# A change to a kernel

A Trainium2 kernel in Tile. Each change is traced through the code before it is run; then its result is given, and at the end why.

## The inputs

From the reference program:

~~~python
D_MODEL = 1024
BATCH = 1
SEQ = 512
DEPTH = 2
CHUNK = 64
Q_BLOCK = 128
N_MIXERS = 2
ATTN_HEADS = 8
ATTN_HEAD_DIM = 64
ATTN_WIDTH = ATTN_HEADS * 2 * ATTN_HEAD_DIM
ROPE_DIM = ATTN_HEAD_DIM // 4
ROPE_THETA = 500000.0
CONV_WIDTH = 3
CONV_CH = D_MODEL
D_FF = -(-8 * D_MODEL // (3 * 256)) * 256
ALPHA = (2 * DEPTH) ** 0.25
BETA = (8 * DEPTH) ** -0.25
N_ATTN_LAYERS = (DEPTH + 1) // 2
N_CONV_LAYERS = DEPTH // 2
LN_EPS = 1e-5
NEG_INF = -1e30
kernel_name = "hybrid_diffattn_shortconv_deepnorm"
_drawn_inputs = setup_inputs
def setup_inputs(seed: int = 0) -> dict:
    key = jax.random.key(seed)
    ks = jax.random.split(key, 18)
    f32 = jnp.float32
    def nrm(k, shape, scale):
        return jax.random.normal(k, shape, f32) * scale
    NA, NC, Dh = N_ATTN_LAYERS, N_CONV_LAYERS, ATTN_HEAD_DIM
    return {
        'x': nrm(ks[0], (BATCH, SEQ, D_MODEL), 1.0),
        'attn_w_qkv': nrm(ks[1], (NA, D_MODEL, 3 * ATTN_WIDTH), D_MODEL ** -0.5),
        'attn_w_o': nrm(ks[2], (NA, ATTN_WIDTH, D_MODEL), ATTN_WIDTH ** -0.5 * BETA),
        'attn_lambda_q1': nrm(ks[3], (NA, Dh), 0.1),
        'attn_lambda_k1': nrm(ks[4], (NA, Dh), 0.1),
        'attn_lambda_q2': nrm(ks[5], (NA, Dh), 0.1),
        'attn_lambda_k2': nrm(ks[6], (NA, Dh), 0.1),
        'attn_subln_g': 1.0 + nrm(ks[7], (NA, 2 * Dh), 0.02),
        'conv_w_in': nrm(ks[8], (NC, D_MODEL, 3 * CONV_CH), D_MODEL ** -0.5),
        'conv_w': nrm(ks[9], (NC, CONV_WIDTH, CONV_CH), CONV_WIDTH ** -0.5),
        'conv_w_out': nrm(ks[10], (NC, CONV_CH, D_MODEL), CONV_CH ** -0.5 * BETA),
        'ffn_w_gate': nrm(ks[11], (DEPTH, D_MODEL, D_FF), D_MODEL ** -0.5),
        'ffn_w_up': nrm(ks[12], (DEPTH, D_MODEL, D_FF), D_MODEL ** -0.5),
        'ffn_w_down': nrm(ks[13], (DEPTH, D_FF, D_MODEL), D_FF ** -0.5 * BETA),
        'ln1_g': 1.0 + nrm(ks[14], (DEPTH, D_MODEL), 0.02),
        'ln1_b': nrm(ks[15], (DEPTH, D_MODEL), 0.02),
        'ln2_g': 1.0 + nrm(ks[16], (DEPTH, D_MODEL), 0.02),
        'ln2_b': nrm(ks[17], (DEPTH, D_MODEL), 0.02),
    }
def setup_inputs(seed=0):
    import zlib
    import numpy as np
    out = dict(_drawn_inputs(seed))
    spreads = {}
    factors = {'attn_lambda_q1': 6.489,
     'attn_lambda_k1': 4.713,
     'attn_lambda_q2': 8.0,
     'attn_subln_g': 8.0}
    for name, (base, spread) in spreads.items():
        noise = np.random.default_rng([zlib.crc32(name.encode()), seed]).standard_normal(out[name].shape)
        drawn = base * np.exp(spread * noise) if base else spread * noise
        out[name] = __import__('jax').numpy.asarray(drawn.astype(out[name].dtype))
    for name, factor in factors.items():
        out[name] = (out[name] * factor).astype(out[name].dtype)
    return out
~~~

## The kernel

This version passes the check below.

~~~python
import math
from contextlib import ExitStack
import numpy as np
import concourse.bass as bass
import concourse.tile as tile
from concourse import mybir
from concourse._compat import with_exitstack
from concourse.masks import make_identity
F32 = mybir.dt.float32
F32R = mybir.dt.float32r
AF = mybir.ActivationFunctionType
ALU = mybir.AluOpType
AX = mybir.AxisListType
P = 128
S = 512
D = 1024
H = 8
DH = 64
DFF = 2816
NT = S // P
KD = D // P
KF = DFF // P
ALPHA = 4.0 ** 0.25
EPS = 1e-5
LAM0 = 0.8 - 0.6 * math.exp(-0.3 * 0)
NEG = -1e30
DOWN_GROUPS = (2, 4, 4, 4, 4, 4)
PROJ_GROUPS = (4, 4)
@with_exitstack
def trunk(ctx: ExitStack, tc: tile.TileContext, t: dict):
    nc = tc.nc
    const = ctx.enter_context(tc.tile_pool(name="const", bufs=1))
    act = ctx.enter_context(tc.tile_pool(name="act", bufs=1))
    wpool = ctx.enter_context(tc.tile_pool(name="wpool", bufs=2))
    work = ctx.enter_context(tc.tile_pool(name="work", bufs=2))
    small = ctx.enter_context(tc.tile_pool(name="small", bufs=6))
    psum = ctx.enter_context(tc.tile_pool(name="psum", bufs=8, space=bass.MemoryType.PSUM))
    def bank(name):
        return psum.tile([P, 512], F32, tag="ps", name=name)
    def split(hi, lo, src, scale=None):
        if scale is None:
            nc.scalar.copy(hi, src)
            nc.vector.tensor_tensor(lo, src, hi.bitcast(F32), op=ALU.subtract)
        else:
            nc.scalar.activation(hi, src, AF.Copy, scale=scale)
            nc.vector.scalar_tensor_tensor(
                lo, src, scale, hi.bitcast(F32), op0=ALU.mult, op1=ALU.subtract
            )
    def weights(src, k, n, name):
        raw = wpool.tile([P, k, n], F32, tag="raw", name=f"raw_{name}")
        nc.sync.dma_start(raw, src)
        hi = wpool.tile([P, k, n], F32R, tag="whi", name=f"whi_{name}")
        lo = wpool.tile([P, k, n], F32R, tag="wlo", name=f"wlo_{name}")
        split(hi, lo, raw)
        return hi, lo
    def mm3(out, lhs, rhs, first, last):
        (lh, ll), (rh, rl) = lhs, rhs
        nc.tensor.matmul(out, lh, rh, start=first, stop=False)
        nc.tensor.matmul(out, lh, rl, start=False, stop=False)
        nc.tensor.matmul(out, ll, rh, start=False, stop=last)
    ident = const.tile([P, P], F32, name="ident")
    make_identity(nc, ident)
    mhalf = const.tile([P, 4], F32, name="mhalf")
    nc.gpsimd.memset(mhalf, -0.5)
    def rsqrt(out, in_):
        nc.gpsimd.tensor_tensor(out, in_, mhalf[:, : out.shape[-1]], op=ALU.pow)
    res = act.tile([P, NT, D], F32, name="res")
    def new_xT(name):
        hi = act.tile([P, KD, S], F32R, tag="xT_hi", name=f"{name}_hi")
        lo = act.tile([P, KD, S], F32R, tag="xT_lo", name=f"{name}_lo")
        return hi, lo
    def load_norm(g, b, name):
        gt = work.tile([P, D], F32, tag="ln_g", name=f"g_{name}", bufs=1)
        bt = work.tile([P, D], F32, tag="ln_b", name=f"b_{name}", bufs=1)
        nc.sync.dma_start(gt, g.partition_broadcast(P))
        nc.sync.dma_start(bt, b.partition_broadcast(P))
        return gt, bt
    def norm_tile(tt, stats, gb, xT, out, name):
        g, b = gb
        r = res[:, tt, :]
        mv = small.tile([P, 2], F32, tag="mv", name=f"mv_{name}_{tt}")
        nc.vector.bn_aggr(mv, stats)
        ve = small.tile([P, 1], F32, tag="ve", name=f"ve_{name}_{tt}")
        nc.vector.tensor_scalar_add(ve, mv[:, 1:2], EPS)
        rstd = small.tile([P, 1], F32, tag="rstd", name=f"rstd_{name}_{tt}")
        rsqrt(rstd, ve)
        nc.vector.scalar_tensor_tensor(r, r, mv[:, 0:1], g, op0=ALU.subtract, op1=ALU.mult)
        for hf in range(2):
            sl = slice(hf * 512, (hf + 1) * 512)
            nc.vector.scalar_tensor_tensor(
                r[:, sl], r[:, sl], rstd, b[:, sl], op0=ALU.mult, op1=ALU.add
            )
            if out is not None:
                nc.sync.dma_start(out[tt * P : (tt + 1) * P, sl], r[:, sl])
                continue
            tp = bank(f"tp_{name}_{tt}_{hf}")
            for j in range(4):
                nc.tensor.transpose(
                    tp[:, j * P : (j + 1) * P], r[:, hf * 512 + j * P : hf * 512 + (j + 1) * P], ident
                )
            ks = slice(hf * 4, hf * 4 + 4)
            ts = slice(tt * P, (tt + 1) * P)
            split(xT[0][:, ks, ts], xT[1][:, ks, ts], tp.rearrange("p (k q) -> p k q", k=4))
    def project_norm(lhs, w, groups, gb, xT, out, name):
        offs = [sum(groups[:i]) for i in range(len(groups))]
        kt_all = sum(groups)
        tail = len(groups) - 2
        stats = [
            small.tile([P, 2, 6], F32, tag="stats", name=f"st_{name}_{tt}") for tt in range(NT)
        ]
        def lhs_of(k, tt):
            ts = slice(tt * P, (tt + 1) * P)
            return lhs[0][:, k, ts], lhs[1][:, k, ts]
        for hf in range(2):
            sl = slice(hf * 512, (hf + 1) * 512)
            ps = [bank(f"o_{name}_{hf}_{tt}") for tt in range(NT)]
            wt = []
            for gi, n in enumerate(groups):
                wg = weights(w[:, hf, offs[gi] : offs[gi] + n, :], n, 512, f"{name}_{hf}_{gi}")
                wt.append(wg)
                if hf == 1 and gi >= tail:
                    continue
                for j in range(n):
                    k = offs[gi] + j
                    for tt in range(NT):
                        mm3(ps[tt], lhs_of(k, tt), (wg[0][:, j, :], wg[1][:, j, :]),
                            k == 0, k == kt_all - 1)
            for tt in range(NT):
                if hf == 1:
                    for gi in range(tail, len(groups)):
                        for j in range(groups[gi]):
                            k = offs[gi] + j
                            mm3(ps[tt], lhs_of(k, tt), (wt[gi][0][:, j, :], wt[gi][1][:, j, :]),
                                k == 0, k == kt_all - 1)
                r = res[:, tt, sl]
                nc.vector.scalar_tensor_tensor(r, r, ALPHA, ps[tt], op0=ALU.mult, op1=ALU.add)
                nc.vector.bn_stats(stats[tt][:, hf, :], r)
                if hf == 1:
                    norm_tile(tt, stats[tt], gb, xT, out, name)
    xT = new_xT("x0")
    with ExitStack() as actx:
        attn = actx.enter_context(tc.tile_pool(name="attn", bufs=1))
        ahead = actx.enter_context(tc.tile_pool(name="ahead", bufs=2))
        v_sb = attn.tile([P, NT, D], F32, name="v_sb")
        oT = (
            attn.tile([P, H, S], F32R, name="oT_hi"),
            attn.tile([P, H, S], F32R, name="oT_lo"),
        )
        tabs = attn.tile([P, 4, S], F32, name="tabs")
        lam4 = attn.tile([P, 4, DH], F32, name="lam4")
        gsub = attn.tile([P, 1], F32, name="gsub")
        for k in range(KD):
            raw = ahead.tile([P, S], F32, tag="sw", name=f"xraw_{k}")
            nc.sync.dma_start(raw, t["xT"][:, k, :])
            split(xT[0][:, k, :], xT[1][:, k, :], raw)
        for ch in range(2):
            ps = [bank(f"v_{ch}_{tt}") for tt in range(NT)]
            for kg in range(4):
                wg = weights(t["wv"][:, ch, 2 * kg : 2 * kg + 2, :], 2, 512, f"v{ch}_{kg}")
                for j in range(2):
                    k = 2 * kg + j
                    for tt in range(NT):
                        ts = slice(tt * P, (tt + 1) * P)
                        mm3(ps[tt], (xT[0][:, k, ts], xT[1][:, k, ts]),
                            (wg[0][:, j, :], wg[1][:, j, :]), k == 0, k == KD - 1)
            for tt in range(NT):
                nc.scalar.copy(v_sb[:, tt, ch * 512 : (ch + 1) * 512], ps[tt])
        nc.sync.dma_start(tabs, t["rope"])
        nc.sync.dma_start(lam4, t["lam"].partition_broadcast(P))
        nc.sync.dma_start(gsub, t["subg"])
        nc.sync.dma_start(res, t["x"].rearrange("(t p) d -> p t d", p=P))
        nc.vector.tensor_scalar_mul(gsub, gsub, 1.0 - LAM0)
        ldot = attn.tile([P, 2], F32, name="ldot")
        lprod = attn.tile([P, 2, DH], F32, name="lprod")
        nc.vector.tensor_tensor(lprod, lam4[:, 0::2, :], lam4[:, 1::2, :], op=ALU.mult)
        nc.vector.reduce_sum(ldot, lprod, axis=AX.X)
        nc.scalar.activation(ldot, ldot, AF.Exp)
        nlam = attn.tile([P, 1], F32, name="nlam")
        nc.vector.tensor_tensor(nlam, ldot[:, 1:2], ldot[:, 0:1], op=ALU.subtract)
        nc.vector.tensor_scalar_add(nlam, nlam, -LAM0)
        swap = [i + 8 if i < 8 else i - 8 if i < 16 else i for i in range(32)]
        def project_qk(h):
            wg = weights(t["wqk"][h], KD, 256, f"qk{h}")
            out = []
            for i, nm in enumerate("qk"):
                ps = bank(f"{nm}_{h}")
                for k in range(KD):
                    cs = slice(i * P, (i + 1) * P)
                    mm3(ps, (wg[0][:, k, cs], wg[1][:, k, cs]),
                        (xT[0][:, k, :], xT[1][:, k, :]), k == 0, k == KD - 1)
                sw = ahead.tile([P, S], F32, tag="sw", name=f"sw_{nm}{h}")
                nc.vector.stream_shuffle(sw, ps, swap)
                rot = ahead.tile([P, S], F32, tag=f"rot{nm}", name=f"rot_{nm}{h}")
                nc.vector.tensor_tensor(rot, ps, tabs[:, 2 * i, :], op=ALU.mult)
                nc.gpsimd.tensor_tensor(sw, sw, tabs[:, 2 * i + 1, :], op=ALU.mult)
                nc.vector.tensor_tensor(rot, rot, sw, op=ALU.add)
                hi = ahead.tile([P, S], F32R, tag=f"hi{nm}", name=f"hi_{nm}{h}")
                lo = ahead.tile([P, S], F32R, tag=f"lo{nm}", name=f"lo_{nm}{h}")
                split(hi, lo, rot)
                out.append((rot, hi, lo))
            return out
        def scores(h, qk):
            (q, q_hi, q_lo), (k, k_hi, k_lo) = qk
            maps = []
            for qt in range(NT):
                n = (qt + 1) * P
                qs = slice(qt * P, (qt + 1) * P)
                ps = [bank(f"s_{h}_{qt}_{c}") for c in range(2)]
                rows = [slice(c * DH, (c + 1) * DH) for c in range(2)]
                if qt == 0:
                    for c in range(2):
                        nc.tensor.matmul(ps[c][:, :n], q[rows[c], qs], k[rows[c], :n], start=True, stop=True)
                else:
                    for step, (a, b) in enumerate(((q_hi, k_hi), (q_hi, k_lo), (q_lo, k_hi))):
                        for c in range(2):
                            nc.tensor.matmul(ps[c][:, :n], a[rows[c], qs], b[rows[c], :n],
                                             start=step == 0, stop=step == 2)
                pr = []
                for c in range(2):
                    nc.vector.memset(ps[c][:DH, n - DH : n], NEG)
                    nm = small.tile([P, 1], F32, tag="nm", name=f"nm_{h}_{qt}_{c}")
                    nc.vector.tensor_reduce(nm, ps[c][:, :n], axis=AX.X, op=ALU.max, negate=True)
                    pc = ahead.tile([P, S], F32, tag=f"p{c}", name=f"p_{h}_{qt}_{c}")
                    sm = small.tile([P, 1], F32, tag="sm", name=f"sm_{h}_{qt}_{c}")
                    nc.scalar.activation(pc[:, :n], ps[c][:, :n], AF.Exp, bias=nm, accum_out=sm)
                    rs = small.tile([P, 1], F32, tag=f"rs{c}", name=f"rs_{h}_{qt}_{c}")
                    nc.vector.reciprocal(rs, sm)
                    pr.append((pc, rs))
                (p0, r0), (p1, r1) = pr
                nc.vector.tensor_scalar(p1[:, :n], p1[:, :n], r1, nlam, op0=ALU.mult, op1=ALU.mult)
                am = ahead.tile([P, S], F32, tag="am", name=f"am_{h}_{qt}", bufs=4)
                nc.vector.scalar_tensor_tensor(am[:, :n], p0[:, :n], r0, p1[:, :n], op0=ALU.mult, op1=ALU.add)
                maps.append(am)
            return maps
        def values(h, maps):
            hs = slice(h * P, (h + 1) * P)
            ops = bank(f"o_{h}")
            for qt in range(NT):
                n = (qt + 1) * P
                tp = bank(f"aT_{h}_{qt}")
                for kb in range(qt + 1):
                    nc.tensor.transpose(tp[:, kb * P : (kb + 1) * P], maps[qt][:, kb * P : (kb + 1) * P], ident)
                aT = ahead.tile([P, S], F32, tag="aT", name=f"aTs_{h}_{qt}")
                if qt % 2:
                    nc.vector.tensor_copy(aT[:, :n], tp[:, :n])
                else:
                    nc.scalar.copy(aT[:, :n], tp[:, :n])
                for kb in range(qt + 1):
                    nc.tensor.matmul(ops[:, qt * P : (qt + 1) * P], aT[:, kb * P : (kb + 1) * P],
                                     v_sb[:, kb, hs], start=kb == 0, stop=kb == qt)
            sq = ahead.tile([P, S], F32, tag="sq", name=f"sq_{h}", bufs=1)
            nc.scalar.activation(sq, ops, AF.Square)
            ms = small.tile([P, NT], F32, tag="ms", name=f"ms_{h}")
            nc.vector.reduce_sum(ms, sq.rearrange("p (t e) -> p t e", t=NT), axis=AX.X)
            nc.vector.tensor_scalar(ms, ms, 1.0 / P, EPS, op0=ALU.mult, op1=ALU.add)
            rr = small.tile([P, NT], F32, tag="rr", name=f"rr_{h}")
            rsqrt(rr, ms)
            on = ahead.tile([P, NT, P], F32, tag="on", name=f"on_{h}", bufs=1)
            nc.vector.tensor_tensor(on, ops.rearrange("p (t e) -> p t e", t=NT),
                                    rr.unsqueeze(2).broadcast_to([P, NT, P]), op=ALU.mult)
            tp = bank(f"oT_{h}")
            for qt in range(NT):
                nc.tensor.transpose(tp[:, qt * P : (qt + 1) * P], on[:, qt, :], ident)
            split(oT[0][:, h, :], oT[1][:, h, :], tp, scale=gsub)
        qk = {}
        maps = {}
        for h in range(H + 2):
            if h < H:
                qk[h] = project_qk(h)
            if 0 <= h - 1 < H:
                maps[h - 1] = scores(h - 1, qk.pop(h - 1))
            if 0 <= h - 2 < H:
                values(h - 2, maps.pop(h - 2))
        gb = load_norm(t["ln1_g"][0:1, :], t["ln1_b"][0:1, :], "a0")
        xT1 = new_xT("x1")
        project_norm(oT, t["wo"], PROJ_GROUPS, gb, xT1, None, "wo")
    def swiglu(i, xT, xT_next, out):
        with ExitStack() as fctx:
            ffn = fctx.enter_context(tc.tile_pool(name=f"ffn{i}", bufs=1))
            fwork = fctx.enter_context(tc.tile_pool(name=f"fwork{i}", bufs=2))
            hT = (
                ffn.tile([P, KF, S], F32R, name=f"hT_hi{i}"),
                ffn.tile([P, KF, S], F32R, name=f"hT_lo{i}"),
            )
            def part(ps, wg, ts):
                for j in range(2):
                    cs = slice(j * P, (j + 1) * P)
                    for k in range(KD):
                        mm3(ps[j][:, ts], (wg[0][:, k, cs], wg[1][:, k, cs]),
                            (xT[0][:, k, ts], xT[1][:, k, ts]), k == 0, k == KD - 1)
            def finish(ft, ps):
                sg = fwork.tile([P, S], F32, tag="sg", name=f"sg{i}_{ft}")
                nc.scalar.activation(sg, ps[0], AF.Silu)
                nc.vector.tensor_tensor(sg, sg, ps[1], op=ALU.mult)
                split(hT[0][:, ft, :], hT[1][:, ft, :], sg)
            lead = 2
            wgs, pss = [], []
            for ft in range(lead):
                wgs.append(weights(t["wgu"][i, ft], KD, 256, f"gu{i}_{ft}"))
                pss.append([bank(f"gu{i}_{ft}_{j}") for j in range(2)])
                part(pss[ft], wgs[ft], slice(0, 256))
            for ft in range(lead):
                part(pss[ft], wgs[ft], slice(256, 512))
                finish(ft, pss[ft])
            for ft in range(lead, KF):
                wg = weights(t["wgu"][i, ft], KD, 256, f"gu{i}_{ft}")
                ps = [bank(f"gu{i}_{ft}_{j}") for j in range(2)]
                part(ps, wg, slice(0, S))
                finish(ft, ps)
            gb = load_norm(t["ln2_g"][i : i + 1, :], t["ln2_b"][i : i + 1, :], f"f{i}")
            project_norm(hT, t["wdn"][i], DOWN_GROUPS, gb, xT_next, out, f"dn{i}")
    xT2 = new_xT("x2")
    swiglu(0, xT1, xT2, None)
    with ExitStack() as cctx:
        cv = cctx.enter_context(tc.tile_pool(name="cv", bufs=1))
        cwork = cctx.enter_context(tc.tile_pool(name="cwork", bufs=2))
        zT = (
            cv.tile([P, KD, S], F32R, name="zT_hi"),
            cv.tile([P, KD, S], F32R, name="zT_lo"),
        )
        wc = cv.tile([P, KD, 3], F32, name="wc")
        nc.sync.dma_start(wc, t["wconv"])
        def cweights(ct):
            return [weights(t["win"][ct][:, 4 * g : 4 * g + 4, :], 4, 384, f"in{ct}_{g}") for g in range(2)]
        def cpart(ps, wgs, ts):
            for k in range(KD):
                wg, j = wgs[k // 4], k % 4
                for i in range(3):
                    cs = slice(i * P, (i + 1) * P)
                    mm3(ps[i][:, ts], (wg[0][:, j, cs], wg[1][:, j, cs]),
                        (xT2[0][:, k, ts], xT2[1][:, k, ts]), k == 0, k == KD - 1)
        def cfinish(ct, ps):
            cg = cwork.tile([P, S], F32, tag="cg", name=f"cg_{ct}")
            nc.scalar.copy(cg, ps[1])
            u = cwork.tile([P, S + 2], F32, tag="u", name=f"u_{ct}")
            nc.gpsimd.memset(u[:, 0:2], 0.0)
            nc.vector.tensor_tensor(u[:, 2:], cg, ps[2], op=ALU.mult)
            y = cwork.tile([P, S], F32, tag="y", name=f"y_{ct}")
            nc.scalar.activation(y, u[:, 0:S], AF.Copy, scale=wc[:, ct, 0:1])
            for j in (1, 2):
                nc.vector.scalar_tensor_tensor(y, u[:, j : j + S], wc[:, ct, j : j + 1], y,
                                               op0=ALU.mult, op1=ALU.add)
            nc.vector.tensor_tensor(y, y, ps[0], op=ALU.mult)
            split(zT[0][:, ct, :], zT[1][:, ct, :], y)
        w0 = cweights(0)
        ps0 = [bank(f"in0_{i}") for i in range(3)]
        cpart(ps0, w0, slice(0, 256))
        cpart(ps0, w0, slice(256, 512))
        cfinish(0, ps0)
        for ct in range(1, KD):
            w = cweights(ct)
            ps = [bank(f"in{ct}_{i}") for i in range(3)]
            cpart(ps, w, slice(0, S))
            cfinish(ct, ps)
        gb = load_norm(t["ln1_g"][1:2, :], t["ln1_b"][1:2, :], "c1")
        xT3 = new_xT("x3")
        project_norm(zT, t["wco"], PROJ_GROUPS, gb, xT3, None, "wco")
    swiglu(1, xT3, None, t["out"])
def _rope():
    pos = np.arange(S, dtype=np.float32)
    inv = np.float32(500000.0) ** (-np.arange(0, 16, 2, dtype=np.float32) / np.float32(16))
    ang = (pos[:, None] * inv[None, :].astype(np.float32)).astype(np.float32)
    cos, sin = np.cos(ang).T, np.sin(ang).T
    c = np.ones((64, S), np.float32)
    s = np.zeros((64, S), np.float32)
    c[:8], c[8:16] = cos, cos
    s[:8], s[8:16] = -sin, sin
    c, s = np.concatenate([c, c]), np.concatenate([s, s])
    k = np.float32(DH ** -0.5)
    return np.ascontiguousarray(np.stack([c * k, s * k, c, s], axis=1).astype(np.float32))
def kernel(**inputs):
    import concourse.bacc as bacc
    from concourse.bass_utils import run_bass_kernel_spmd
    a = {k: np.asarray(v) for k, v in inputs.items()}
    def rows(w):
        return w.reshape(-1, P, w.shape[-1]).transpose(1, 0, 2)
    def halves(w):
        return w.reshape(-1, P, 2, 512).transpose(1, 2, 0, 3)
    qkv = a["attn_w_qkv"][0]
    qk = np.stack([qkv[:, :D].reshape(D, H, P), qkv[:, D : 2 * D].reshape(D, H, P)], axis=2)
    win = a["conv_w_in"][0].reshape(KD, P, 3, KD, P).transpose(3, 1, 0, 2, 4)
    gu = np.stack([a["ffn_w_gate"].reshape(2, KD, P, KF, P), a["ffn_w_up"].reshape(2, KD, P, KF, P)], axis=4)
    arrays = {
        "x": a["x"][0],
        "xT": rows(a["x"][0].T),
        "wv": halves(qkv[:, 2 * D :]),
        "wqk": qk.reshape(KD, P, H, 2 * P).transpose(2, 1, 0, 3),
        "wo": halves(a["attn_w_o"][0]),
        "lam": np.stack([a["attn_lambda_q1"], a["attn_lambda_k1"], a["attn_lambda_q2"], a["attn_lambda_k2"]], axis=1),
        "subg": a["attn_subln_g"][0][:, None],
        "rope": _rope(),
        "win": win.reshape(KD, P, KD, 3 * P),
        "wconv": a["conv_w"][0].reshape(3, KD, P).transpose(2, 1, 0),
        "wco": halves(a["conv_w_out"][0]),
        "wgu": gu.transpose(0, 3, 2, 1, 4, 5).reshape(2, KF, P, KD, 2 * P),
        "wdn": np.stack([halves(a["ffn_w_down"][i]) for i in range(2)]),
        "ln1_g": a["ln1_g"], "ln1_b": a["ln1_b"], "ln2_g": a["ln2_g"], "ln2_b": a["ln2_b"],
    }
    arrays = {f"in_{k}": np.ascontiguousarray(v) for k, v in arrays.items()}
    nc = bacc.Bacc("TRN2", target_bir_lowering=False, num_devices=1, dynamic_dma_scratch_size=1024)
    t = {
        k[3:]: nc.dram_tensor(k, v.shape, mybir.dt.from_np(v.dtype), kind="ExternalInput").ap()
        for k, v in arrays.items()
    }
    t["out"] = nc.dram_tensor("out_y", (S, D), F32, kind="ExternalOutput").ap()
    with tile.TileContext(nc) as tc:
        trunk(tc, t)
    r = run_bass_kernel_spmd(nc, [arrays], core_ids=[0])
    return r.results[0]["out_y"].reshape(1, S, D)
~~~

## The check

Each version is built for the chip and then run in the instruction-level simulator with its race detector on. The run must end, and the outputs must be finite and agree with the reference within bounds. A version can fail by a data race, a semaphore race, a deadlock, NaN or inf, wrong values, a read of memory that it has not written, or a refusal by the build. The simulator fills memory that was never written with NaN and refuses most reads of bytes that still belong to an earlier tile. Tile gives a tile its slot at its first write; tiles of one tag take their slots in the order in which the code first writes them, while other ready work may be reordered; a deadlock over slots is found when the kernel is built. The race detector takes semaphore waits and drains, with what follows from them, as order. Queue order serves between TensorE's matmuls and transposes, except in the row-tile case below; on another engine it does not order a compute instruction's write after an earlier compute instruction's read, whatever the distance. It also counts as data races, when nothing orders them, two engines on one PSUM bank and 32-partition quadrant, reads included; two matmuls from different row tiles of one tiling mode into one bank and quadrant; and two Pool instructions in which different Q7 cores both read or both write the same 16 partitions, the cores being counted from each operand's start partition. A wait on an engine's compute instruction covers its earlier compute instructions. Most reads of SBUF or PSUM bytes last written under another tensor's name are refused, padding included.

## Change 1, to the kernel above

~~~diff
--- before.py
+++ after.py
@@ -84,59 +84,75 @@
         nc.vector.tensor_scalar_add(ve, mv[:, 1:2], EPS)
         rstd = small.tile([P, 1], F32, tag="rstd", name=f"rstd_{name}_{tt}")
         rsqrt(rstd, ve)
-        nc.vector.scalar_tensor_tensor(r, r, mv[:, 0:1], g, op0=ALU.subtract, op1=ALU.mult)
         for hf in range(2):
             sl = slice(hf * 512, (hf + 1) * 512)
+            nc.vector.scalar_tensor_tensor(
+                r[:, sl], r[:, sl], mv[:, 0:1], g[:, sl], op0=ALU.subtract, op1=ALU.mult
+            )
             nc.vector.scalar_tensor_tensor(
                 r[:, sl], r[:, sl], rstd, b[:, sl], op0=ALU.mult, op1=ALU.add
             )
             if out is not None:
                 nc.sync.dma_start(out[tt * P : (tt + 1) * P, sl], r[:, sl])
-                continue
-            tp = bank(f"tp_{name}_{tt}_{hf}")
-            for j in range(4):
-                nc.tensor.transpose(
-                    tp[:, j * P : (j + 1) * P], r[:, hf * 512 + j * P : hf * 512 + (j + 1) * P], ident
-                )
-            ks = slice(hf * 4, hf * 4 + 4)
-            ts = slice(tt * P, (tt + 1) * P)
-            split(xT[0][:, ks, ts], xT[1][:, ks, ts], tp.rearrange("p (k q) -> p k q", k=4))
-    def project_norm(lhs, w, groups, gb, xT, out, name):
+        def turn():
+            for hf in range(2):
+                tp = bank(f"tp_{name}_{tt}_{hf}")
+                for j in range(4):
+                    c = hf * 512 + j * P
+                    nc.tensor.transpose(tp[:, j * P : (j + 1) * P], r[:, c : c + P], ident)
+                ks = slice(hf * 4, hf * 4 + 4)
+                ts = slice(tt * P, (tt + 1) * P)
+                split(xT[0][:, ks, ts], xT[1][:, ks, ts], tp.rearrange("p (k q) -> p k q", k=4))
+        return turn if out is None else (lambda: None)
+    def project_norm(lhs, w, groups, gb, xT, out, name, early=None):
         offs = [sum(groups[:i]) for i in range(len(groups))]
-        kt_all = sum(groups)
+        last = sum(groups) - 1
         tail = len(groups) - 2
         stats = [
             small.tile([P, 2, 6], F32, tag="stats", name=f"st_{name}_{tt}") for tt in range(NT)
         ]
-        def lhs_of(k, tt):
+        turns = []
+        def group(hf, gi):
+            return weights(
+                w[:, hf, offs[gi] : offs[gi] + groups[gi], :], groups[gi], 512, f"{name}_{hf}_{gi}"
+            )
+        def step(ps, wg, gi, j, tt):
+            k = offs[gi] + j
             ts = slice(tt * P, (tt + 1) * P)
-            return lhs[0][:, k, ts], lhs[1][:, k, ts]
-        for hf in range(2):
-            sl = slice(hf * 512, (hf + 1) * 512)
-            ps = [bank(f"o_{name}_{hf}_{tt}") for tt in range(NT)]
-            wt = []
+            mm3(ps[tt], (lhs[0][:, k, ts], lhs[1][:, k, ts]), (wg[0][:, j, :], wg[1][:, j, :]),
+                k == 0, k == last)
+        def residual(ps, hf, tt):
+            r = res[:, tt, hf * 512 : (hf + 1) * 512]
+            nc.vector.scalar_tensor_tensor(r, r, ALPHA, ps[tt], op0=ALU.mult, op1=ALU.add)
+            nc.vector.bn_stats(stats[tt][:, hf, :], r)
+        ps = [bank(f"o_{name}_0_{tt}") for tt in range(NT)]
+        if early is not None:
+            early(ps, group, step)
+        else:
             for gi, n in enumerate(groups):
-                wg = weights(w[:, hf, offs[gi] : offs[gi] + n, :], n, 512, f"{name}_{hf}_{gi}")
-                wt.append(wg)
-                if hf == 1 and gi >= tail:
-                    continue
+                wg = group(0, gi)
                 for j in range(n):
-                    k = offs[gi] + j
                     for tt in range(NT):
-                        mm3(ps[tt], lhs_of(k, tt), (wg[0][:, j, :], wg[1][:, j, :]),
-                            k == 0, k == kt_all - 1)
-            for tt in range(NT):
-                if hf == 1:
-                    for gi in range(tail, len(groups)):
-                        for j in range(groups[gi]):
-                            k = offs[gi] + j
-                            mm3(ps[tt], lhs_of(k, tt), (wt[gi][0][:, j, :], wt[gi][1][:, j, :]),
-                                k == 0, k == kt_all - 1)
-                r = res[:, tt, sl]
-                nc.vector.scalar_tensor_tensor(r, r, ALPHA, ps[tt], op0=ALU.mult, op1=ALU.add)
-                nc.vector.bn_stats(stats[tt][:, hf, :], r)
-                if hf == 1:
-                    norm_tile(tt, stats[tt], gb, xT, out, name)
+                        step(ps, wg, gi, j, tt)
+        for tt in range(NT):
+            residual(ps, 0, tt)
+        ps = [bank(f"o_{name}_1_{tt}") for tt in range(NT)]
+        wt = []
+        for gi, n in enumerate(groups):
+            wt.append(group(1, gi))
+            if gi < tail:
+                for j in range(n):
+                    for tt in range(NT):
+                        step(ps, wt[gi], gi, j, tt)
+        for tt in range(NT):
+            for gi in range(tail, len(groups)):
+                for j in range(groups[gi]):
+                    step(ps, wt[gi], gi, j, tt)
+            if turns:
+                turns[-1]()
+            residual(ps, 1, tt)
+            turns.append(norm_tile(tt, stats[tt], gb, xT, out, name))
+        return turns[-1]
     xT = new_xT("x0")
     with ExitStack() as actx:
         attn = actx.enter_context(tc.tile_pool(name="attn", bufs=1))
@@ -149,105 +165,128 @@
         tabs = attn.tile([P, 4, S], F32, name="tabs")
         lam4 = attn.tile([P, 4, DH], F32, name="lam4")
         gsub = attn.tile([P, 1], F32, name="gsub")
+        ldot = attn.tile([P, 2], F32, name="ldot")
+        lprod = attn.tile([P, 2, DH], F32, name="lprod")
+        nlam = attn.tile([P, 1], F32, name="nlam")
         for k in range(KD):
             raw = ahead.tile([P, S], F32, tag="sw", name=f"xraw_{k}")
             nc.sync.dma_start(raw, t["xT"][:, k, :])
             split(xT[0][:, k, :], xT[1][:, k, :], raw)
-        for ch in range(2):
-            ps = [bank(f"v_{ch}_{tt}") for tt in range(NT)]
-            for kg in range(4):
-                wg = weights(t["wv"][:, ch, 2 * kg : 2 * kg + 2, :], 2, 512, f"v{ch}_{kg}")
-                for j in range(2):
-                    k = 2 * kg + j
-                    for tt in range(NT):
-                        ts = slice(tt * P, (tt + 1) * P)
-                        mm3(ps[tt], (xT[0][:, k, ts], xT[1][:, k, ts]),
-                            (wg[0][:, j, :], wg[1][:, j, :]), k == 0, k == KD - 1)
-            for tt in range(NT):
-                nc.scalar.copy(v_sb[:, tt, ch * 512 : (ch + 1) * 512], ps[tt])
-        nc.sync.dma_start(tabs, t["rope"])
-        nc.sync.dma_start(lam4, t["lam"].partition_broadcast(P))
-        nc.sync.dma_start(gsub, t["subg"])
-        nc.sync.dma_start(res, t["x"].rearrange("(t p) d -> p t d", p=P))
-        nc.vector.tensor_scalar_mul(gsub, gsub, 1.0 - LAM0)
-        ldot = attn.tile([P, 2], F32, name="ldot")
-        lprod = attn.tile([P, 2, DH], F32, name="lprod")
-        nc.vector.tensor_tensor(lprod, lam4[:, 0::2, :], lam4[:, 1::2, :], op=ALU.mult)
-        nc.vector.reduce_sum(ldot, lprod, axis=AX.X)
-        nc.scalar.activation(ldot, ldot, AF.Exp)
-        nlam = attn.tile([P, 1], F32, name="nlam")
-        nc.vector.tensor_tensor(nlam, ldot[:, 1:2], ldot[:, 0:1], op=ALU.subtract)
-        nc.vector.tensor_scalar_add(nlam, nlam, -LAM0)
+            if k == 0:
+                first = [weights(t["wqk"][0][:, 0:2, :], 2, 256, "qk0_0")]
+            elif k % 2 == 0:
+                first.append(weights(t["wqk"][0][:, k : k + 2, :], 2, 256, f"qk0_{k // 2}"))
+        def consts():
+            nc.sync.dma_start(tabs, t["rope"])
+            nc.sync.dma_start(lam4, t["lam"].partition_broadcast(P))
+            nc.sync.dma_start(gsub, t["subg"])
+            nc.sync.dma_start(res, t["x"].rearrange("(t p) d -> p t d", p=P))
+            nc.vector.tensor_scalar_mul(gsub, gsub, 1.0 - LAM0)
+            nc.vector.tensor_tensor(lprod, lam4[:, 0::2, :], lam4[:, 1::2, :], op=ALU.mult)
+            nc.vector.reduce_sum(ldot, lprod, axis=AX.X)
+            nc.scalar.activation(ldot, ldot, AF.Exp)
+            nc.vector.tensor_tensor(nlam, ldot[:, 1:2], ldot[:, 0:1], op=ALU.subtract)
+            nc.vector.tensor_scalar_add(nlam, nlam, -LAM0)
         swap = [i + 8 if i < 8 else i - 8 if i < 16 else i for i in range(32)]
+        qk = {h: {} for h in range(H)}
+        maps = {h: [None] * NT for h in range(H)}
+        heads = {}
+        def rotate(h, i, ps):
+            nm = "qk"[i]
+            sw = ahead.tile([P, S], F32, tag="sw", name=f"sw_{nm}{h}")
+            nc.vector.stream_shuffle(sw, ps, swap)
+            rot = ahead.tile([P, S], F32, tag=f"rot{nm}", name=f"rot_{nm}{h}")
+            nc.vector.tensor_tensor(rot, ps, tabs[:, 2 * i, :], op=ALU.mult)
+            nc.gpsimd.tensor_tensor(sw, sw, tabs[:, 2 * i + 1, :], op=ALU.mult)
+            nc.vector.tensor_tensor(rot, rot, sw, op=ALU.add)
+            hi = ahead.tile([P, S], F32R, tag=f"hi{nm}", name=f"hi_{nm}{h}")
+            lo = ahead.tile([P, S], F32R, tag=f"lo{nm}", name=f"lo_{nm}{h}")
+            split(hi, lo, rot)
+            qk[h][nm] = (rot, hi, lo)
         def project_qk(h):
-            wg = weights(t["wqk"][h], KD, 256, f"qk{h}")
-            out = []
-            for i, nm in enumerate("qk"):
-                ps = bank(f"{nm}_{h}")
-                for k in range(KD):
-                    cs = slice(i * P, (i + 1) * P)
-                    mm3(ps, (wg[0][:, k, cs], wg[1][:, k, cs]),
+            state = {}
+            def part(i, kp):
+                if h == 0:
+                    state["w"] = first[kp]
+                elif (i, kp) == (1, 0):
+                    state["w"] = weights(t["wqk"][h], KD, 256, f"qk{h}")
+                if kp == 0:
+                    state["ps", i] = bank(f"{'qk'[i]}_{h}")
+                ps, wg = state["ps", i], state["w"]
+                cs = slice(i * P, (i + 1) * P)
+                for k in (2 * kp, 2 * kp + 1):
+                    j = k % 2 if h == 0 else k
+                    mm3(ps, (wg[0][:, j, cs], wg[1][:, j, cs]),
                         (xT[0][:, k, :], xT[1][:, k, :]), k == 0, k == KD - 1)
-                sw = ahead.tile([P, S], F32, tag="sw", name=f"sw_{nm}{h}")
-                nc.vector.stream_shuffle(sw, ps, swap)
-                rot = ahead.tile([P, S], F32, tag=f"rot{nm}", name=f"rot_{nm}{h}")
-                nc.vector.tensor_tensor(rot, ps, tabs[:, 2 * i, :], op=ALU.mult)
-                nc.gpsimd.tensor_tensor(sw, sw, tabs[:, 2 * i + 1, :], op=ALU.mult)
-                nc.vector.tensor_tensor(rot, rot, sw, op=ALU.add)
-                hi = ahead.tile([P, S], F32R, tag=f"hi{nm}", name=f"hi_{nm}{h}")
-                lo = ahead.tile([P, S], F32R, tag=f"lo{nm}", name=f"lo_{nm}{h}")
-                split(hi, lo, rot)
-                out.append((rot, hi, lo))
-            return out
-        def scores(h, qk):
-            (q, q_hi, q_lo), (k, k_hi, k_lo) = qk
-            maps = []
-            for qt in range(NT):
-                n = (qt + 1) * P
-                qs = slice(qt * P, (qt + 1) * P)
-                ps = [bank(f"s_{h}_{qt}_{c}") for c in range(2)]
-                rows = [slice(c * DH, (c + 1) * DH) for c in range(2)]
-                if qt == 0:
+                if kp == 3:
+                    rotate(h, i, ps)
+            order = [(i, kp) for kp in range(4) for i in (1, 0)] if h == 0 else [
+                (i, kp) for i in (1, 0) for kp in range(4)]
+            return [lambda i=i, kp=kp: part(i, kp) for i, kp in order]
+        def project_v(pair, th):
+            state = {}
+            def part(u, half):
+                tt = 2 * th + u
+                if (u, half) == (0, 0):
+                    state["ps"] = bank(f"v_{pair}_{th}")
+                    if th == 0:
+                        heads[pair] = weights(t["wv"][pair], KD, 256, f"v{pair}")
+                ps, wg = state["ps"], heads[pair]
+                ts = slice(tt * P, (tt + 1) * P)
+                for k in range(4 * half, 4 * half + 4):
+                    mm3(ps[:, u * 256 : (u + 1) * 256], (xT[0][:, k, ts], xT[1][:, k, ts]),
+                        (wg[0][:, k, :], wg[1][:, k, :]), k == 0, k == KD - 1)
+                if (u, half) == (1, 1):
+                    nc.scalar.copy(v_sb[:, 2 * th : 2 * th + 2, pair * 256 : (pair + 1) * 256],
+                                   ps.rearrange("p (t e) -> p t e", t=2))
+            return [lambda u=u, half=half: part(u, half) for u in range(2) for half in range(2)]
+        def scores(h, qt):
+            (q, q_hi, q_lo), (k, k_hi, k_lo) = qk[h]["q"], qk[h]["k"]
+            n = (qt + 1) * P
+            qs = slice(qt * P, (qt + 1) * P)
+            ps = [bank(f"s_{h}_{qt}_{c}") for c in range(2)]
+            rows = [slice(c * DH, (c + 1) * DH) for c in range(2)]
+            if qt == 0:
+                for c in range(2):
+                    nc.tensor.matmul(ps[c][:, :n], q[rows[c], qs], k[rows[c], :n], start=True, stop=True)
+            else:
+                for step, (a, b) in enumerate(((q_hi, k_hi), (q_hi, k_lo), (q_lo, k_hi))):
                     for c in range(2):
-                        nc.tensor.matmul(ps[c][:, :n], q[rows[c], qs], k[rows[c], :n], start=True, stop=True)
-                else:
-                    for step, (a, b) in enumerate(((q_hi, k_hi), (q_hi, k_lo), (q_lo, k_hi))):
-                        for c in range(2):
-                            nc.tensor.matmul(ps[c][:, :n], a[rows[c], qs], b[rows[c], :n],
-                                             start=step == 0, stop=step == 2)
-                pr = []
-                for c in range(2):
-                    nc.vector.memset(ps[c][:DH, n - DH : n], NEG)
-                    nm = small.tile([P, 1], F32, tag="nm", name=f"nm_{h}_{qt}_{c}")
-                    nc.vector.tensor_reduce(nm, ps[c][:, :n], axis=AX.X, op=ALU.max, negate=True)
-                    pc = ahead.tile([P, S], F32, tag=f"p{c}", name=f"p_{h}_{qt}_{c}")
-                    sm = small.tile([P, 1], F32, tag="sm", name=f"sm_{h}_{qt}_{c}")
-                    nc.scalar.activation(pc[:, :n], ps[c][:, :n], AF.Exp, bias=nm, accum_out=sm)
-                    rs = small.tile([P, 1], F32, tag=f"rs{c}", name=f"rs_{h}_{qt}_{c}")
-                    nc.vector.reciprocal(rs, sm)
-                    pr.append((pc, rs))
-                (p0, r0), (p1, r1) = pr
-                nc.vector.tensor_scalar(p1[:, :n], p1[:, :n], r1, nlam, op0=ALU.mult, op1=ALU.mult)
-                am = ahead.tile([P, S], F32, tag="am", name=f"am_{h}_{qt}", bufs=4)
-                nc.vector.scalar_tensor_tensor(am[:, :n], p0[:, :n], r0, p1[:, :n], op0=ALU.mult, op1=ALU.add)
-                maps.append(am)
-            return maps
-        def values(h, maps):
-            hs = slice(h * P, (h + 1) * P)
-            ops = bank(f"o_{h}")
-            for qt in range(NT):
-                n = (qt + 1) * P
-                tp = bank(f"aT_{h}_{qt}")
-                for kb in range(qt + 1):
-                    nc.tensor.transpose(tp[:, kb * P : (kb + 1) * P], maps[qt][:, kb * P : (kb + 1) * P], ident)
-                aT = ahead.tile([P, S], F32, tag="aT", name=f"aTs_{h}_{qt}")
-                if qt % 2:
-                    nc.vector.tensor_copy(aT[:, :n], tp[:, :n])
-                else:
-                    nc.scalar.copy(aT[:, :n], tp[:, :n])
-                for kb in range(qt + 1):
-                    nc.tensor.matmul(ops[:, qt * P : (qt + 1) * P], aT[:, kb * P : (kb + 1) * P],
-                                     v_sb[:, kb, hs], start=kb == 0, stop=kb == qt)
+                        nc.tensor.matmul(ps[c][:, :n], a[rows[c], qs], b[rows[c], :n],
+                                         start=step == 0, stop=step == 2)
+            pr = []
+            for c in range(2):
+                nc.vector.memset(ps[c][:DH, n - DH : n], NEG)
+                nm = small.tile([P, 1], F32, tag="nm", name=f"nm_{h}_{qt}_{c}")
+                nc.vector.tensor_reduce(nm, ps[c][:, :n], axis=AX.X, op=ALU.max, negate=True)
+                pc = ahead.tile([P, S], F32, tag=f"p{c}", name=f"p_{h}_{qt}_{c}")
+                sm = small.tile([P, 1], F32, tag="sm", name=f"sm_{h}_{qt}_{c}")
+                nc.scalar.activation(pc[:, :n], ps[c][:, :n], AF.Exp, bias=nm, accum_out=sm)
+                rs = small.tile([P, 1], F32, tag=f"rs{c}", name=f"rs_{h}_{qt}_{c}")
+                nc.vector.reciprocal(rs, sm)
+                pr.append((pc, rs))
+            (p0, r0), (p1, r1) = pr
+            nc.vector.tensor_scalar(p1[:, :n], p1[:, :n], r1, nlam, op0=ALU.mult, op1=ALU.mult)
+            am = ahead.tile([P, S], F32, tag="am", name=f"am_{h}_{qt}", bufs=3)
+            nc.vector.scalar_tensor_tensor(am[:, :n], p0[:, :n], r0, p1[:, :n], op0=ALU.mult, op1=ALU.add)
+            maps[h][qt] = am
+        def turn_map(h, qt):
+            n = (qt + 1) * P
+            tp = bank(f"aT_{h}_{qt}")
+            for kb in range(qt + 1):
+                nc.tensor.transpose(tp[:, kb * P : (kb + 1) * P], maps[h][qt][:, kb * P : (kb + 1) * P], ident)
+            aT = ahead.tile([P, S], F32, tag="aT", name=f"aTs_{h}_{qt}")
+            nc.scalar.copy(aT[:, :n], tp[:, :n])
+            maps[h][qt] = aT
+        def values(h, qt):
+            if qt == 0:
+                heads["o", h] = bank(f"o_{h}")
+            ops = heads["o", h]
+            for kb in range(qt + 1):
+                nc.tensor.matmul(ops[:, qt * P : (qt + 1) * P], maps[h][qt][:, kb * P : (kb + 1) * P],
+                                 v_sb[:, kb, h * P : (h + 1) * P], start=kb == 0, stop=kb == qt)
+            if qt < NT - 1:
+                return
             sq = ahead.tile([P, S], F32, tag="sq", name=f"sq_{h}", bufs=1)
             nc.scalar.activation(sq, ops, AF.Square)
             ms = small.tile([P, NT], F32, tag="ms", name=f"ms_{h}")
@@ -258,23 +297,49 @@
             on = ahead.tile([P, NT, P], F32, tag="on", name=f"on_{h}", bufs=1)
             nc.vector.tensor_tensor(on, ops.rearrange("p (t e) -> p t e", t=NT),
                                     rr.unsqueeze(2).broadcast_to([P, NT, P]), op=ALU.mult)
+            heads["n", h] = on
+        def turn_head(h):
             tp = bank(f"oT_{h}")
             for qt in range(NT):
-                nc.tensor.transpose(tp[:, qt * P : (qt + 1) * P], on[:, qt, :], ident)
+                nc.tensor.transpose(tp[:, qt * P : (qt + 1) * P], heads["n", h][:, qt, :], ident)
             split(oT[0][:, h, :], oT[1][:, h, :], tp, scale=gsub)
-        qk = {}
-        maps = {}
-        for h in range(H + 2):
-            if h < H:
-                qk[h] = project_qk(h)
-            if 0 <= h - 1 < H:
-                maps[h - 1] = scores(h - 1, qk.pop(h - 1))
-            if 0 <= h - 2 < H:
-                values(h - 2, maps.pop(h - 2))
+        def attend(h):
+            steps = {i: [] for i in range(14)}
+            for qt, i in zip(range(NT), (0, 1, 2, 3)):
+                steps[i].append(lambda qt=qt: scores(h, qt))
+            for qt, i in zip(range(NT), (4, 5, 7, 9)):
+                steps[i].append(lambda qt=qt: turn_map(h, qt))
+            for qt, i in zip(range(NT), (6, 7, 9, 11)):
+                steps[i].append(lambda qt=qt: values(h, qt))
+            return steps
+        for h in range(H):
+            parts = project_qk(h) + project_v(h // 2, h % 2)
+            steps = attend(h - 1) if h else {}
+            for i, part in enumerate(parts):
+                part()
+                if h == 0 and i == 7:
+                    consts()
+                for f in steps.get(i, ()):
+                    f()
+                if i == 2 and h >= 2:
+                    turn_head(h - 2)
+        def early(ps, group, step):
+            steps = attend(H - 1)
+            wgs = [group(0, 0), group(0, 1)]
+            parts = [(h, th) for h in range(H) for th in range(2)]
+            for i, (h, th) in enumerate(parts):
+                if i == 14:
+                    turn_head(H - 1)
+                for tt in (2 * th, 2 * th + 1):
+                    step(ps, wgs[h // 4], h // 4, h % 4, tt)
+                for f in steps.get(i, ()):
+                    f()
+                if i == 2:
+                    turn_head(H - 2)
         gb = load_norm(t["ln1_g"][0:1, :], t["ln1_b"][0:1, :], "a0")
         xT1 = new_xT("x1")
-        project_norm(oT, t["wo"], PROJ_GROUPS, gb, xT1, None, "wo")
-    def swiglu(i, xT, xT_next, out):
+        turn = project_norm(oT, t["wo"], PROJ_GROUPS, gb, xT1, None, "wo", early)
+    def swiglu(i, xT, turn, xT_next, out):
         with ExitStack() as fctx:
             ffn = fctx.enter_context(tc.tile_pool(name=f"ffn{i}", bufs=1))
             fwork = fctx.enter_context(tc.tile_pool(name=f"fwork{i}", bufs=2))
@@ -299,6 +364,8 @@
                 wgs.append(weights(t["wgu"][i, ft], KD, 256, f"gu{i}_{ft}"))
                 pss.append([bank(f"gu{i}_{ft}_{j}") for j in range(2)])
                 part(pss[ft], wgs[ft], slice(0, 256))
+                if ft == 0:
+                    turn()
             for ft in range(lead):
                 part(pss[ft], wgs[ft], slice(256, 512))
                 finish(ft, pss[ft])
@@ -308,9 +375,9 @@
                 part(ps, wg, slice(0, S))
                 finish(ft, ps)
             gb = load_norm(t["ln2_g"][i : i + 1, :], t["ln2_b"][i : i + 1, :], f"f{i}")
-            project_norm(hT, t["wdn"][i], DOWN_GROUPS, gb, xT_next, out, f"dn{i}")
+            return project_norm(hT, t["wdn"][i], DOWN_GROUPS, gb, xT_next, out, f"dn{i}")
     xT2 = new_xT("x2")
-    swiglu(0, xT1, xT2, None)
+    turn = swiglu(0, xT1, turn, xT2, None)
     with ExitStack() as cctx:
         cv = cctx.enter_context(tc.tile_pool(name="cv", bufs=1))
         cwork = cctx.enter_context(tc.tile_pool(name="cwork", bufs=2))
@@ -345,6 +412,7 @@
         w0 = cweights(0)
         ps0 = [bank(f"in0_{i}") for i in range(3)]
         cpart(ps0, w0, slice(0, 256))
+        turn()
         cpart(ps0, w0, slice(256, 512))
         cfinish(0, ps0)
         for ct in range(1, KD):
@@ -354,8 +422,8 @@
             cfinish(ct, ps)
         gb = load_norm(t["ln1_g"][1:2, :], t["ln1_b"][1:2, :], "c1")
         xT3 = new_xT("x3")
-        project_norm(zT, t["wco"], PROJ_GROUPS, gb, xT3, None, "wco")
-    swiglu(1, xT3, None, t["out"])
+        turn = project_norm(zT, t["wco"], PROJ_GROUPS, gb, xT3, None, "wco")
+    swiglu(1, xT3, turn, None, t["out"])
 def _rope():
     pos = np.arange(S, dtype=np.float32)
     inv = np.float32(500000.0) ** (-np.arange(0, 16, 2, dtype=np.float32) / np.float32(16))
@@ -383,7 +451,7 @@
     arrays = {
         "x": a["x"][0],
         "xT": rows(a["x"][0].T),
-        "wv": halves(qkv[:, 2 * D :]),
+        "wv": qkv[:, 2 * D :].reshape(KD, P, 4, 2 * P).transpose(2, 1, 0, 3),
         "wqk": qk.reshape(KD, P, H, 2 * P).transpose(2, 1, 0, 3),
         "wo": halves(a["attn_w_o"][0]),
         "lam": np.stack([a["attn_lambda_q1"], a["attn_lambda_k1"], a["attn_lambda_q2"], a["attn_lambda_k2"]], axis=1),
~~~

### Trace

1. The diff, hunk by hunk.
- `norm_tile`: the subtract-and-scale moves into the `hf` loop on halves of `res`; the transposes into `xT` become a deferred `turn()`, with banks of tag `ps`.
- `project_norm`: split into `group`, `step`, `residual`; gains `early`; returns the last `turn`.
- `ldot`, `lprod`, `nlam` declared earlier in `attn`.
- x loop: for even `k`, a `weights(t["wqk"][0][:, k : k + 2, :], 2, 256, ...)` call kept in `first`; tags `raw`, `whi`, `wlo` of `wpool`, `bufs=2`.
- The V projection is removed from the front; the constant loads become `consts()`.
- `rotate`, `project_qk`, `project_v`: projections cut into parts; `heads[pair]` holds V weights; one bank holds two 256-column groups.
- `scores`, `turn_map`, `values`: per `(h, qt)`; `turn_head`: per `h`; tag `am` goes from 4 to 3 slots; the `aT` copy is always on ScalarE.
- `attend`, the head loop, `early`: a new interleaving of those parts.
- `swiglu` and the conv block call the deferred `turn()`.
- `"wv"` becomes shape [4, 128, 8, 256].

2. `first` in the x loop. Trips k=0, 2, 4, 6 make four `whi` and four `wlo` tiles: `qk0_0` to `qk0_3`, with two slots per tag. Are four tiles needed live at once? For h=0 the order is `[(i, kp) for kp in range(4) for i in (1, 0)]`, so `first[0]` is read by parts (1,0) and (0,0) only, k=0 and 1, and then is free. `whi_qk0_2` is written at trip k=4 and waits for those matmuls. They read `xT[:, 0:2]` and `first[0]`, all written by trips 0 and 1, and need banks `k_0` and `q_0`, with all 8 free. `whi_qk0_3` waits for parts (1,1) and (0,1), which read k=2, 3 and `first[1]`. The chain has no cycle in its data, since each waiting write depends only on matmuls fed by earlier trips.

3. `consts()` at h=0. Parts 0 to 7 are (1,0), (0,0), (1,1), (0,1), (1,2), (0,2), (1,3), (0,3). `if kp == 3: rotate(h, i, ps)` fires in part 6 and part 7. The head loop reads `part()` and then `if h == 0 and i == 7: consts()`. So both `rotate(0, 1)` and `rotate(0, 0)` are traced before `nc.sync.dma_start(tabs, t["rope"])`. Who writes `tabs` before `nc.vector.tensor_tensor(rot, ps, tabs[:, 2 * i, :], op=ALU.mult)`? No line does. The read comes first in the code, so the DMA is ordered after it as a later write, and the reads at i=1 of `tabs[:, 2, :]` and `tabs[:, 3, :]` meet unwritten bytes. If the kernel runs, this is a certain read of unwritten memory. How the builder treats a tile whose first access is a read, when slots come at first write, is not printed. Outside `consts()`, `nlam`, `gsub` and `res` are first read at h=1 or later, after `consts()`.

4. Weight slots across heads. First writes of tag `whi` in code order: `qk0_0` to `qk0_3`, `v0` (h=0, `th == 0`), `qk1`, `qk2`, `v1`, `qk3`, and so on. `v0` is read at h=0 parts 8 to 11 and again at h=1 parts 8 to 11 through `heads[pair]`. `qk1` takes the other slot at h=1 part 0 and is finished at part 7. `qk2` takes the slot of `qk1`; `v1` takes the slot of `v0`, finished at h=1. At h=7: `v3` and `qk7` live, then `early` loads `wgs` for two groups after both finish. Two slots are enough at every point.

5. `project_v`. `wv[pair]` is [128, 8, 256], columns `pair*256` onward of V, which are heads `2*pair` and `2*pair+1`. Order (0,0), (0,1), (1,0), (1,1): group u=0 ends at k=7 before u=1 starts with `k == 0`. The Trainium skill, "PSUM — Partial Sum Buffer", states that the first matmul of a group clears written-bits over the bank and leaves data, so the finished u=0 columns survive. Token tiles: th=0 writes tt 0, 1 at even h; th=1 writes tt 2, 3 at odd h. `attend(0)` runs during h=1: `values(0, 0)` at i=6 and `values(0, 1)` at i=7 read tt 0, 1; `values(0, 2)` at i=9 reads `v_sb[:, 2, 0:128]`. That copy is traced in part 11, `(u, half) == (1, 1)`. So at i=9 `v_sb[:, 2, ...]` of pair 0 is not yet written: a second read of unwritten bytes, for every even head. `values(0, 3)` at i=11 follows `part()` and is covered.

6. Tag `am`, three slots. `scores` at i=0 to 3 write `am_0` to `am_3`; `turn_map(h, 0)` at i=4 frees `am_0`. `am_3` waits for that release. The transpose in `turn_map(h, 0)`, which frees `am_0`, needs only `am_0`, `ident` and a bank `aT_h_0`. Banks share tag `ps` and are first written in code order: `s_h_3_0`, `s_h_3_1` come before `aT_h_0`. The score banks are freed by the Exp into `pc`, which needs slots of `p0` and `p1` (two each); those of qt=1 are freed when `am_1` is written, which has a slot. So `s_h_3` drains into `pc` without `am_3`, the bank for `aT_h_0` arrives, and `am_3` proceeds. No cycle in the steady heads.

7. Tag `aT`, two slots: `aTs_0` (i=4), `aTs_1` (i=5), `values 0` (i=6) frees the first, `aTs_2` (i=7) then `values 1`, `aTs_3` (i=9). It fits. Tag `on`, one slot: `on_{h-1}` is written at i=11 of trip h, and `turn_head(h-1)` reads it at i=2 of trip h+1, before `on_h`. Closed by `if i == 2 and h >= 2`.

8. Banks in `early`. The four `ps` banks are first written at i=0 (tt 0, 1) and i=1 (tt 2, 3) and are held until `residual`, after i=15. Four remain. In code order: `s_7_0` (2), `s_7_1` (2), `s_7_2` (2), `oT_6`, `s_7_3` (2), `aT_7_0`, `aT_7_1`, `o_7`, `aT_7_2`, `aT_7_3`, `oT_7`. `s_7_2` waits for `s_7_0` to be read by Exp, which needs nothing later. `o_7` holds one bank to i=11, leaving three in rotation. Reads of `oT`: head 6 at i=12, 13, after `turn_head(H - 2)` at i=2; head 7 at i=14, 15, after `turn_head(H - 1)`; head 5 was turned at trip h=7. All are written first.

9. Deferred `turn`. `xT1` shares tags `xT_hi`, `xT_lo` (one slot) with `xT`, whose last reader is `project_v` at h=7. In `swiglu`, `part(..., slice(0, 256))` reads tt 0, 1, already turned; `turn()` for tt=3 precedes `slice(256, 512)`. For `xT2`, the last reader of `xT1` is the gate loop, before the down projection. `res[:, 3]` is read by `turn` before the next `residual`. The conv block follows the same order with `turn()` between its two `cpart` calls.

10. Space. `am` loses one 2 KiB slot per partition, and no weight tile passes 8192 bytes per partition, the size already in use. No growth.

11. Weighing. Slot use closes in steps 2, 4, 6, 7 and 8, the front loop being the tightest. Two faults are certain on every schedule: `tabs` read in `rotate(0, 1)` before its DMA (step 3), and `v_sb` tile 2 read in `values(0, 2)` before its copy (step 5). The `tabs` read at h=0 is met first. The forecast is a failure on a read of memory never written, with a refusal at build over the unwritten tile as the lesser alternative.

Verdict before the run: it reads memory that it has not written, or goes out of bounds (chance of passing: 2 in 100).

### Result

The version read memory that it had not written, or went out of bounds.

~~~text
RuntimeError: Attempt to read data for sbuf tensor tabs_92 (id: 14) accessed memory that's uninitialized
~~~

## Trying a fix

Step 3 found it: `tabs_92` is `tabs`, which `rotate(0, 1)` reads in part 6 while `consts()` loads it after part 7. The loads must be traced before part 6. Step 5's early read of `v_sb` is the same slip, so `values(h, 2)` moves to i=11.

~~~diff
--- before.py
+++ after.py
@@ -310,5 +310,5 @@
             for qt, i in zip(range(NT), (4, 5, 7, 9)):
                 steps[i].append(lambda qt=qt: turn_map(h, qt))
-            for qt, i in zip(range(NT), (6, 7, 9, 11)):
+            for qt, i in zip(range(NT), (6, 7, 11, 11)):
                 steps[i].append(lambda qt=qt: values(h, qt))
             return steps
@@ -317,7 +317,7 @@
             steps = attend(h - 1) if h else {}
             for i, part in enumerate(parts):
+                if h == 0 and i == 6:
+                    consts()
                 part()
-                if h == 0 and i == 7:
-                    consts()
                 for f in steps.get(i, ()):
                     f()
~~~

`tabs` is now loaded before either rotation of head 0, and the V copy in part 11 precedes `values(h, 2)` and `values(h, 3)`. The new risk is the two slots of `aT`: `aTs_2` and `aTs_3` now both live until i=11, but `values` 0 and 1 have freed those slots by i=7. One bank for `o_h` and one for V still leave six. What remains is a slot deadlock in the front loop or an unseen later fault. Chance of passing: 85 in 100.

The patched version passed the check.

The patched version passed, so both hunks together suffice; neither was tested alone, and it was not run on a chip. The patch cures the fault. It gives up the place of `values(h, 2)` between parts 9 and 10, also for odd heads, whose V tiles are complete before their `attend` steps are traced. Calling `consts()` before the head loop would serve as well for `tabs`.

## Why change 1 failed

The rule comes from the code and the stated check: a read is served only by a write traced before it, and most reads of unwritten bytes are refused. In the original kernel the `tabs` DMA and both halves of the V projection stood before the head loop, so every reader in the loop came after its writer.

The same rule covers the second fault, which the first one stopped the run from reaching. At trips 1, 3, 5 and 7, `values(h, 2)` for heads 0, 2, 4 and 6 was traced at i=9, two parts ahead of the copy into `v_sb` tile 2.

A chip would be harmed too (not run): head 0's q and k would be multiplied by stale SBUF contents.

The trace in hindsight. Step 3 decided it: "both `rotate(0, 1)` and `rotate(0, 0)` are traced before" the `tabs` DMA.

Step 3 left open how the builder treats a tile that is read before its first write. The kernel was built and the simulator refused the read, which settles it. The build also found no slot deadlock, in line with steps 2, 4, 6, 7 and 8. Step 6 did not count the projection banks held beside the score banks, so the build closes that part.

Step 5's fault on `v_sb` holds by the code (read at i=9, copy in part 11), but the run stopped before it. The patched version mends both places at once, so its pass does not show that second fault by itself.

To carry over. When constant loads are wrapped in a function and called from inside an interleaved list of parts, number the parts and confirm that the call is traced before the first part that reads each constant, including whether it stands before or after `part()` at the same index. Do the same for any deferred producer, such as a copy made only in the last part.
